# A change to a kernel

A Trainium2 kernel in Tile for eight cores. Each change is traced through the code before it is run; then its result is given, and at the end why.

## The inputs

From the reference program:

~~~python
D_MODEL = 1024
BATCH = 1
SEQ = 2048
DEPTH = 1
N_META = 16
SSM_WIDTH = D_MODEL // 2
SSM_GROUP = 16
SSM_GROUPS = SSM_WIDTH // SSM_GROUP
SSM_STATE = 64
MLSTM_WIDTH = D_MODEL // 2
MLSTM_HEADS = 4
MLSTM_HEAD_DIM = MLSTM_WIDTH // MLSTM_HEADS
MLSTM_CHUNK = 64
QK_CONV = 4
FFN_DIM = 2816
FFN_CONV = 3
NORM_EPS = 1e-6
PAD_LOG_INPUT_GATE = -1e4
IN_WIDTHS = (SSM_WIDTH, MLSTM_WIDTH, MLSTM_WIDTH, MLSTM_WIDTH, MLSTM_WIDTH, MLSTM_HEADS, MLSTM_HEADS, D_MODEL, D_MODEL)
IN_SPLITS = tuple(int(s) for s in np.cumsum(IN_WIDTHS)[:-1])
N_IN = int(sum(IN_WIDTHS))
kernel_name = 'hybrid_s5_mlstm_gated_trunk'
~~~

The reference program's inputs, by name, type and shape, before any split over the cores:

~~~text
x: bfloat16 [1, 2048, 1024]
meta_tokens: bfloat16 [16, 1024]
g_mix_pre: bfloat16 [1, 1024]
g_mix_post: bfloat16 [1, 1024]
w_in: bfloat16 [1, 1024, 4616]
b_gates: bfloat16 [1, 8]
ssm_lambda_re: bfloat16 [1, 32, 64]
ssm_lambda_im: bfloat16 [1, 32, 64]
ssm_b_re: bfloat16 [1, 32, 64, 16]
ssm_b_im: bfloat16 [1, 32, 64, 16]
ssm_c_re: bfloat16 [1, 32, 16, 64]
ssm_c_im: bfloat16 [1, 32, 16, 64]
ssm_d: bfloat16 [1, 32, 16]
ssm_log_dt: bfloat16 [1, 32]
w_ssm_glu: bfloat16 [1, 512, 512]
w_qk_conv: bfloat16 [1, 4, 1024]
b_qk_conv: bfloat16 [1, 1024]
g_head_norm: bfloat16 [1, 512]
w_branch_ssm: bfloat16 [1, 512, 1024]
w_branch_mlstm: bfloat16 [1, 512, 1024]
w_out: bfloat16 [1, 1024, 1024]
g_ffn_pre: bfloat16 [1, 1024]
g_ffn_post: bfloat16 [1, 1024]
w_ffn_gate: bfloat16 [1, 1024, 2816]
w_ffn_up: bfloat16 [1, 1024, 2816]
w_ffn_conv: bfloat16 [1, 3, 2816]
b_ffn_conv: bfloat16 [1, 2816]
w_ffn_down: bfloat16 [1, 2816, 1024]
~~~

## The kernel

This version passes the check below. Parts that the changes do not touch are left out, as marked.

~~~python
import math
from contextlib import ExitStack
import concourse.bass as bass
from concourse import mybir
BF = mybir.dt.bfloat16
F32 = mybir.dt.float32
I32 = mybir.dt.int32
ACT = mybir.ActivationFunctionType
ALU = mybir.AluOpType
AX = mybir.AxisListType
GROUPS = [list(range(8))]
MAGIC = 12582912.0
EPS = 1e-6
TWO_PI = 6.283185
QK_SCALE = 128 ** -0.5
TOK0 = 112
NT = 275
C_TAIL = 129
NTAIL = 258
HALVES = ((0, 130), (130, 128))
def input_shard_spec():
    return {}
def _window(ap, offset, dims):
    return bass.AP(ap.tensor, ap.offset + offset, [list(ap.ap[0])] + [list(d) for d in dims])
def kernel(tc, ins, outs):
    nc = tc.nc
    V, A, G, S, T = nc.vector, nc.scalar, nc.gpsimd, nc.sync, nc.tensor
# ... lines 28 to 31 left out
    persist = tc.tile_pool(name="persist", bufs=1)
    slabs = tc.tile_pool(name="slabs", bufs=8)
    psb = tc.psum_pool(name="psb", bufs=2)
    with persist as pp, slabs as wp, psb as ps:
        def bank(dtype=F32, n=512, name="bank", tag="b"):
            return ps.tile([128, n], dtype, tag=tag, name=name, bufs=4 if tag == "b" else 2)
        def slab(name):
            return wp.tile([128, 4096], BF, tag="slab", name=name)
        def hold(ins, after):
            if after is not None:
                tc.add_manual_dep(ins.ins, after.ins.name, mybir.DependencyInfo(mybir.DependencyClass.Sync, mybir.DependencyReason.DATA), reason="pace")
        def load_cols(src, c0, name, nk=8, n=512, after=None):
            t = slab(name)
            v = t[:, 0:nk * n].rearrange("p (k n) -> p k n", k=nk)
            hold(S.dma_start(out=v, in_=src[:, 0:nk, c0:c0 + n]), after)
            return v
        head_cm = tc.tile_pool(name="head", bufs=1)
        hp = head_cm.__enter__()
        st = rn = hp
        xin = st.tile([128, 4, 1024], BF, tag="early", name="xin")
        x0, x1, x2, gpre = xin[:, 0, :], xin[:, 1, :], xin[0:19, 2, :], xin[:, 3, :]
        xs = [x0, x1, x2]
        wgt = st.tile([128, 8, 8], BF, name="wgt")
        bg = st.tile([128, 8], BF, name="bg")
        cw_st = st.tile([40, 128], BF, name="cw_st")
        w_in = ins["w_in"][0].rearrange("(k p) n -> p k n", p=128)
        A.dma_start(out=x2[0:16, :], in_=ins["meta_tokens"][:, :])
        A.dma_start(out=gpre, in_=ins["g_mix_pre"][0].partition_broadcast(128))
        A.dma_start(out=wgt[:], in_=w_in[:, :, 2560:2568])
# ... lines 61 to 63 left out
        b_st = st.tile([64, 2, 4, 16], BF, name="b_st")
        for i, nm in enumerate(("ssm_b_re", "ssm_b_im")):
            S.dma_start(out=b_st[:, i], in_=ins[nm][0].rearrange("(m s) p h -> s p m h", s=8)[bass.ds(pid, 1), :, :, :].squeeze(0))
        d_st = st.tile([4, 16], BF, name="d_st")
        S.dma_start(out=d_st[:], in_=ins["ssm_d"][0].rearrange("(m s) h -> s m h", s=8)[bass.ds(pid, 1), :, :].squeeze(0))
        wk = load_cols(w_in, 1024, "wk")
        A.dma_start(out=bg[:], in_=ins["b_gates"][0].partition_broadcast(128))
        A.dma_start(out=cw_st[0:32, :], in_=ins["w_qk_conv"][0].rearrange("t (m p) -> (t m) p", p=128))
        ident = pp.tile([128, 128], BF, name="ident")
        identf = pp.tile([128, 128], F32, name="identf")
        onesr = pp.tile([128, 128], F32, name="onesr")
        V.memset(onesr[:], 1.0)
        G.affine_select(out=identf[:], in_=onesr[:], pattern=[[-1, 128]], compare_op=ALU.is_equal, fill=0.0, base=0, channel_multiplier=1)
        V.tensor_copy(ident[:], identf[:])
        triu = hp.tile([128, 128], F32, name="triu")
        G.affine_select(out=triu[:], in_=onesr[:], pattern=[[1, 128]], compare_op=ALU.is_ge, fill=0.0, base=0, channel_multiplier=-1)
        maskn = hp.tile([128, 128], BF, name="maskn")
        V.tensor_scalar(maskn[:], triu[:], 1.0, 1e30, op0=ALU.subtract, op1=ALU.mult)
        onesc = pp.tile([128, 2], F32, name="onesc")
        V.memset(onesc[:], 1.0)
        onesb = pp.tile([128, 1], BF, name="onesb")
        V.memset(onesb[:], 1.0)
        mhalf = pp.tile([128, 4], F32, name="mhalf")
        V.memset(mhalf[:], -0.5)
        m0t = st.tile([128, 8], F32, name="m0t")
        V.memset(m0t[:], 0.0)
        V.memset(m0t[:, 0:1], 1.0)
        m0 = st.tile([128, 1], F32, name="m0")
        V.tensor_copy(m0[:], m0t[:, bass.ds(pidv, 1)])
        m1 = st.tile([128, 1], F32, name="m1")
        V.tensor_scalar(m1[:], m0[:], -1.0, 1.0, op0=ALU.mult, op1=ALU.add)
        selc = hp.tile([96, 32], BF, name="selc")
        for b in range(3):
            V.tensor_copy(selc[32 * b:32 * b + 32, :], identf[32 * b:32 * b + 32, 32 * b:32 * b + 32])
        def rstd_pool(outt, ssq, n, eps):
            p, f = ssq.shape[0], ssq.shape[1]
            G.tensor_scalar(outt, ssq, 1.0 / n, eps, op0=ALU.mult, op1=ALU.add)
            return G.tensor_tensor(outt, outt, mhalf[0:p, 0:f], op=ALU.pow)
        lam_st = st.tile([4, 2, 64], BF, name="lam_st")
        for i, nm in enumerate(("ssm_lambda_re", "ssm_lambda_im")):
            G.dma_start(out=lam_st[:, i, :], in_=ins[nm][0].rearrange("(m s) p -> s m p", s=8)[bass.ds(pidg, 1), :, :].squeeze(0))
        ldt = st.tile([128, 4], BF, name="ldt")
# ... lines 106 to 109 left out
        c_st = st.tile([16, 2, 4, 64], BF, name="c_st")
# ... lines 111 to 113 left out
        fv_st = st.tile([108, 128], BF, name="fv_st")
# ... lines 115 to 119 left out
        gfpost = pp.tile([128, 1024], BF, name="gfpost")
        S.dma_start(out=gfpost[:], in_=ins["g_ffn_post"][0].partition_broadcast(128))
        wv = load_cols(w_in, 1536, "wv")
        lam_d = st.tile([4, 2, 2, 64], BF, name="lam_d")
# ... lines 124 to 127 left out
        lam = st.tile([128, 8], F32, name="lam")
        V.tensor_copy(lam[:], tp[:, 0:8])
        lre, lim = lam[:, 0:4], lam[:, 4:8]
        nl = st.tile([128, 33], F32, name="nl")
        nm_ = st.tile([128, 128], F32, name="nm_")
# ... lines 133 to 135 left out
        ph = st.tile([128, 2], F32, name="ph")
        sg = st.tile([128, 2], F32, name="sg")
# ... lines 138 to 140 left out
        sm = st.tile([128, 24, 4], F32, name="sm")
        def sc(i):
            return sm[:, i, :]
        dt, xx, th, tr, r_, T1, E1, mag, sn, cs, sh, nr, ni, den, zr, zi, t16, T16, r16, tmp, tmp2 = (sc(i) for i in range(21))
        A.activation(dt, ldt[:], ACT.Exp)
        V.tensor_tensor(xx, lre, dt, op=ALU.mult)
        V.tensor_tensor(th, lim, dt, op=ALU.mult)
        V.tensor_scalar(tr, th, 1.0 / (2 * math.pi), None, op0=ALU.mult)
        def frac(dst, src, tmpt, eng=V):
            eng.tensor_scalar(tmpt, src, MAGIC, MAGIC, op0=ALU.add, op1=ALU.subtract)
            eng.tensor_tensor(dst, src, tmpt, op=ALU.subtract)
        frac(tr, tr, r_)
        magr = st.tile([128, 4, 33], F32, name="magr")
        V.tensor_tensor(magr[:], xx.unsqueeze(2).to_broadcast([128, 4, 33]), nl[:].unsqueeze(1).to_broadcast([128, 4, 33]), op=ALU.mult)
        mexp = A.activation(magr[:], magr[:], ACT.Exp)
        A.activation(T1, xx, ACT.Tanh, scale=0.5)
        A.activation(T16, xx, ACT.Tanh, scale=8.0)
        hT = pp.tile([128, 8, 387], BF, name="hT")
        xT = pp.tile([128, 8, 275], BF, name="xT")
        V.memset(hT[:, :, 0:TOK0], 0.0)
        xna = st.tile([128, 3, 1024], BF, tag="xq", name="xna")
        rows = [128, 128, 19]
        hcol = [131, 259, 112]
        for i in range(3):
            r = rows[i]
            xn = xna[0:r, i, :]
            ssq = st.tile([r, 1], F32, tag=f"ssq{i}", name="ssq")
# ... lines 168 to 171 left out
            rs = st.tile([r, 1], F32, tag=f"rs{i}", name="rs")
# ... lines 173 to 183 left out
        pool_after.enter_context(tc.issue_after(g_last.ins))
        V.tensor_scalar(hT[:, :, 128:131], hT[:, :, 128:131], m1[:], None, op0=ALU.mult)
        v_last = V.scalar_tensor_tensor(hT[:, :, 128:131], hT[:, :, 125:128], m0[:], hT[:, :, 128:131], op0=ALU.mult, op1=ALU.add)
        tp = bank(BF, 1024)
        T.transpose(tp[:, 0:40], cw_st[:], ident[0:40, 0:40])
        cwf = hp.tile([128, 40], F32, name="cwf")
        V.tensor_copy(cwf[:], tp[:, 0:40])
        grecv = hp.tile([128, 8, 6], F32, name="grecv")
        krecv = hp.tile([128, 8, NT], BF, name="krecv")
        vrecv = hp.tile([128, 8, 195], BF, name="vrecv")
        qrecv = hp.tile([128, 8, NT], BF, name="qrecv")
        urecv = hp.tile([128, 8, 136], BF, name="urecv")
        ex_cm = tc.collective(replica_groups=GROUPS, shared_outs=[grecv[:], krecv[:], vrecv[:], qrecv[:], urecv[:]], sems=5)
        ex1 = ex_cm.__enter__()
        def exchange(cc, i, dst, src, pattern, **kw):
            inc = cc.remote_dma_broadcast_einops(dst, src, remote_sem=cc.sems[i], rearrange=pattern, **kw)
            cc.wait_inc(cc.sems[i], inc, acquire=[dst])
        gps = bank()
        tokc = [0, 131, 259]
# ... lines 203 to 205 left out
        gt = st.tile([128, 3, 8], F32, name="gt")
        V.tensor_tensor(gt[:], gps[:, 0:24].rearrange("p (i g) -> p i g", i=3), bg[:].unsqueeze(1).to_broadcast([128, 3, 8]), op=ALU.add)
        gsend = hp.tile([128, 4, 2, 3, 2], F32, name="gsend")
        fpre = gt[:, :, 4:8]
        ga_ = st.tile([128, 3, 4], F32, name="ga_")
        V.scalar_tensor_tensor(ga_[:], fpre, -1.0, fpre, op0=ALU.mult, op1=ALU.max)
        A.activation(ga_[:], ga_[:], ACT.Exp, scale=-1.0)
        with tc.issue_after(mexp.ins):
            ln = A.activation(ga_[:], ga_[:], ACT.Ln, bias=1.0)
        lf = st.tile([128, 3, 4], F32, name="lf")
        V.scalar_tensor_tensor(lf[:], fpre, 0.0, ga_[:], op0=ALU.min, op1=ALU.subtract)
        pm = st.tile([128, 1], F32, name="pm")
        G.affine_select(out=pm[:], in_=onesc[:, 0:1], pattern=[[0, 1]], compare_op=ALU.is_ge, fill=0.0, base=-112, channel_multiplier=1)
        pmb = st.tile([128, 1], F32, name="pmb")
        V.tensor_scalar(pmb[:], pm[:], 1.0, 1e4, op0=ALU.subtract, op1=ALU.mult)
        V.tensor_scalar(lf[:, 0, :], lf[:, 0, :], pm[:], None, op0=ALU.mult)
        V.tensor_scalar(gt[:, 0, 0:4], gt[:, 0, 0:4], pm[:], pmb[:], op0=ALU.mult, op1=ALU.add)
        for d in range(2):
            V.tensor_copy(gsend[:, :, d, :, 0], gt[:, :, 0:4].rearrange("p i h -> p h i"))
            V.tensor_copy(gsend[:, :, d, :, 1], lf[:].rearrange("p i h -> p h i"))
        exchange(ex1, 0, grecv[:], gsend[:].rearrange("p h d i g -> p (h d) (i g)"), "R p S c -> S p R c")
        after = ExitStack()
        for last in (a_last, v_last, g_last):
            after.enter_context(tc.issue_after(last.ins))
        tp = bank(BF, 1024, tag="s")
        c_d = st.tile([16, 2, 4, 2, 64], BF, name="c_d")
        for i in range(2):
            V.tensor_copy(c_d[:, i], c_st[:, i].unsqueeze(2).to_broadcast([16, 4, 2, 64]))
        d_rep = st.tile([4, 16, 8], BF, name="d_rep")
        V.tensor_copy(d_rep[:], d_st[:].unsqueeze(2).to_broadcast([4, 16, 8]))
        T.transpose(tp[:, 8:12], d_rep[:].rearrange("m h j -> m (h j)"), ident[0:4, 0:4])
        for i in range(2):
            for m in range(4):
                c0 = 64 + 64 * i + 16 * m
                T.transpose(tp[:, c0:c0 + 16], c_d[:, i, m].rearrange("h d p -> h (d p)"), ident[0:16, 0:16])
        dv = st.tile([128, 4], F32, name="dv")
        V.tensor_copy(dv[:], tp[:, 8:12])
        cc = st.tile([128, 2, 4, 16], F32, name="cc")
        V.tensor_copy(cc[:].rearrange("p i m h -> p (i m h)"), tp[:, 64:192])
        dup = st.tile([64, 2, 64], BF, name="dup")
        V.tensor_copy(dup[:], identf[0:64, 0:64].unsqueeze(1).to_broadcast([64, 2, 64]))
        bps = bank(tag="s")
        T.matmul(bps[:, 0:128], dup[:].rearrange("p d q -> p (d q)"), b_st[:].rearrange("p i m h -> p (i m h)"), start=True, stop=True)
        bb = st.tile([128, 2, 4, 16], F32, name="bb")
        V.tensor_copy(bb[:].rearrange("p i m h -> p (i m h)"), bps[:, 0:128])
        bre, bim = bb[:, 0], bb[:, 1]
        ang = st.tile([128, 4, 33], F32, name="ang")
        V.tensor_tensor(ang[:], tr.unsqueeze(2).to_broadcast([128, 4, 33]), nl[:].unsqueeze(1).to_broadcast([128, 4, 33]), op=ALU.mult)
        AB = st.tile([128, 2, 4, 33], F32, name="AB")
        ABt = st.tile([128, 2, 132], F32, name="ABt")
        ABf = AB[:].rearrange("p i m n -> p i (m n)")
        V.tensor_tensor(ABf, ang[:].rearrange("p m n -> p (m n)").unsqueeze(1).to_broadcast([128, 2, 132]), ph[:].unsqueeze(2).to_broadcast([128, 2, 132]), op=ALU.add)
        frac(ABf, ABf, ABt[:])
        V.tensor_scalar(t16, tr, 16.0, None, op0=ALU.mult)
        frac(t16, t16, r_)
        angm = st.tile([128, 4, 128], F32, tag="z1", name="angm")
        angt = st.tile([128, 4, 128], F32, tag="z2", name="angt")
        G.tensor_tensor(angm[:], t16.unsqueeze(2).to_broadcast([128, 4, 128]), nm_[:].unsqueeze(1).to_broadcast([128, 4, 128]), op=ALU.mult)
        frac(angm[:], angm[:], angt[:], G)
        tsin_ = hp.tile([128, 4, 128], F32, name="tsin")
        tcos_ = hp.tile([128, 4, 128], F32, name="tcos")
        after.close()
        for i in range(3):
# ... lines 269 to 271 left out
            for k in range(8):
                T.transpose(tpv[:, k, 0:r], xs[i][:, 128 * k:128 * k + 128], ident[0:r, 0:r])
            A.activation(xT[:, :, hcol[i] - 112:hcol[i] - 112 + r], tpv[:, :, 0:r], ACT.Copy)
        V.tensor_scalar(xT[:, :, 16:19], xT[:, :, 16:19], m1[:], None, op0=ALU.mult)
        V.scalar_tensor_tensor(xT[:, :, 16:19], xT[:, :, 13:16], m0[:], xT[:, :, 16:19], op0=ALU.mult, op1=ALU.add)
        tp = bank(BF, 1024, tag="f")
        T.transpose(tp[:, 0:108], fv_st[:], ident[0:108, 0:108])
        fcw = pp.tile([128, 108], F32, name="fcw")
# ... lines 280 to 283 left out
        def conv_silu(w, ch0, send, steps=None):
            first = None
            for h in range(4):
                b = bank()
                for k in range(8):
                    mm = pin(T.matmul(b[:, 0:278], w[:, k, 128 * h:128 * h + 128], hT[:, k, TOK0 - 3:TOK0 - 3 + 278], start=(k == 0), stop=(k == 7)))
                    first = first or mm
                m = ch0 + h
                acc = st.tile([128, NT], F32, tag="acc", bufs=2, name="acc")
                A.activation(acc[:], b[:, 0:NT], ACT.Identity, bias=cwf[:, 32 + m:33 + m], scale=cwf[:, m:m + 1])
                for tap in range(1, 4):
                    V.scalar_tensor_tensor(acc[:], b[:, tap:tap + NT], cwf[:, 8 * tap + m:8 * tap + m + 1], acc[:], op0=ALU.mult, op1=ALU.add)
                si = A.activation(send[:, 2 * h, :], acc[:], ACT.Silu)
                silus.append(si)
                si = A.activation(send[:, 2 * h + 1, :], acc[:], ACT.Silu)
                if steps is not None:
                    next(steps, None)
            return first, si
        ksend = hp.tile([128, 8, NT], BF, tag="qks", name="ksend")
        with tc.issue_after(ln.ins):
            first, ksilu = conv_silu(wk, 4, ksend)
        wq = load_cols(w_in, 512, "wq", after=first)
        after = ExitStack()
        for last in (silus[0], v_last):
            after.enter_context(tc.issue_after(last.ins))
        A.activation(sn, tr, ACT.Sin, scale=TWO_PI)
        A.activation(sh, tr, ACT.Sin, scale=TWO_PI / 2)
        A.activation(ABf, ABf, ACT.Sin, scale=TWO_PI)
# ... lines 312 to 316 left out
        for i in range(2):
            V.tensor_tensor(AB[:, i], AB[:, i], magr[:], op=ALU.mult)
        A0, B0 = AB[:, 0, :, 0:17], AB[:, 1, :, 0:17]
        A1, B1 = AB[:, 0, :, 17:33], AB[:, 1, :, 17:33]
        ccs = st.tile([128, 2, 4, 16], F32, name="ccs")
        V.tensor_scalar(ccs[:], cc[:], sg[:, 0:1], None, op0=ALU.mult)
        after.close()
        prods = []
        def outer(name, b1, q1, b2, q2, n, n0, op, eng, full=False):
            t = st.tile([128, 4, 2, 16, 8], BF, name=name)
            ta = st.tile([128, 4, 16, n], BF, tag=f"outa{n}", name="ta")
            tb = st.tile([128, 4, 16, n], BF, tag=f"outb{n}", name="tb")
            sh_ = [128, 4, 16, n]
            eng.tensor_tensor(ta[:], b1.unsqueeze(3).to_broadcast(sh_), q1.unsqueeze(2).to_broadcast(sh_), op=ALU.mult)
            prods.append(eng.tensor_tensor(tb[:], b2.unsqueeze(3).to_broadcast(sh_), q2.unsqueeze(2).to_broadcast(sh_), op=ALU.mult))
            for hf in range(2):
                s0 = n0 + 8 * hf
                V.tensor_tensor(t[:, :, hf], ta[:, :, :, s0:s0 + 8], tb[:, :, :, s0:s0 + 8], op=op)
            if not full:
                return t
            tf = st.tile([128, 4, 16, 16], BF, name=name + "f")
            V.tensor_tensor(tf[:], ta[:, :, :, 0:16], tb[:, :, :, 0:16], op=op)
            return t, tf
        Gs = outer("Gs", cc[:, 0], B0, cc[:, 1], A0, 17, 1, ALU.subtract, G)
        with tc.issue_after(prods[-1].ins):
            exchange(ex1, 1, krecv[:], ksend[:], "R p S c -> S p R c")
        vsend = hp.tile([128, 8, 3, 65], BF, name="vsend")
        G.memset(vsend[:, :, :, 64:65], 1.0)
        for i in range(3):
            b = bank()
            for k in range(8):
                mm = pin(T.matmul(b[:, 0:512], hT[:, k, tokc[i]:tokc[i] + 128], wv[:, k, :], start=(k == 0), stop=(k == 7)))
                if i == k == 0:
                    wu = load_cols(w_in, 0, "wu", after=mm)
            A.activation(vsend[:, :, i, 0:64], b[:].rearrange("p (s d) -> p s d", s=8), ACT.Copy)
        exchange(ex1, 2, vrecv[:], vsend[:].rearrange("p s i d -> p s (i d)"), "R p S c -> S p R c")
        with tc.issue_after(ex1.triggers[-1].ins):
            GL, Gt = outer("GL", ccs[:, 0], A0, ccs[:, 1], B0, 17, 1, ALU.add, G, full=True)
        ex = rn.tile([128, 4, 17], F32, name="ex")
        Wl = rn.tile([128, 17], F32, name="Wl")
        Ms = rn.tile([96, 128], BF, name="Ms")
        G.memset(Ms[:], 0.0)
        def scans():
            gr = grecv[:].rearrange("p r (i g) -> p r i g", g=2)
            Lf = rn.tile([128, 17], F32, name="Lf")
            Wi = rn.tile([128, 17], F32, name="Wi")
            V.tensor_copy(Lf[:, 0:1], gr[:, 0, 0:1, 1])
            V.tensor_copy(Lf[:, 1:17].rearrange("p (r i) -> p r i", r=8), gr[:, :, 1:3, 1])
            V.tensor_copy(Wi[:, 0:1], gr[:, 0, 0:1, 0])
            V.tensor_copy(Wi[:, 1:17].rearrange("p (r i) -> p r i", r=8), gr[:, :, 1:3, 0])
            Lex = rn.tile([128, 17], F32, name="Lex")
            V.memset(Lex[:, 0:1], 0.0)
            V.tensor_tensor_scan(Lex[:, 1:17], onesr[:, 0:16], Lf[:, 0:16], 0.0, op0=ALU.mult, op1=ALU.add)
            gb = bank(tag="s")
            fps, wtp, cmp_, mpp, mbp, mtp = gb[:, 0:17], gb[0:17, 32:160], gb[0:1, 160:177], gb[0:17, 192:193], gb[:, 200:218], gb[:, 224:241]
            pin(T.matmul(fps, triu[:], Lf[:], start=True, stop=False))
            pin(T.matmul(fps, onesr[:], Lex[:], start=False, stop=True))
            yield
            Fc = rn.tile([128, 17], F32, name="Fc")
            V.tensor_copy(Fc[:], fps)
            Wc = rn.tile([128, 17], F32, name="Wc")
            V.tensor_tensor(Wc[:], Wi[:], Fc[:], op=ALU.subtract)
            pin(T.transpose(wtp, Wc[:], identf[:]))
            yield
            cm = rn.tile([17, 128], F32, name="cm")
            V.tensor_tensor_scan(cm[:], onesr[0:17, :], wtp, 0.0, op0=ALU.mult, op1=ALU.max)
            pin(T.matmul(cmp_, cm[:, 127:128], identf[0:17, 0:17], start=True, stop=True))
            yield
            Mr = rn.tile([1, 18], F32, name="Mr")
            V.memset(Mr[:, 0:1], 0.0)
            V.tensor_tensor_scan(Mr[:, 1:18], onesr[0:1, 0:17], cmp_, 0.0, op0=ALU.mult, op1=ALU.max)
            pin(T.matmul(mpp, Mr[:, 0:17], onesr[0:1, 0:1], start=True, stop=True))
            pin(T.matmul(mbp, onesr[0:1, :], Mr[:, :], start=True, stop=True))
            yield
            Mt = rn.tile([17, 128], F32, name="Mt")
            mpc = rn.tile([17, 1], F32, name="mpc")
            V.tensor_copy(mpc[:], mpp)
            V.tensor_scalar(Mt[:], cm[:], mpc[:], -1.0, op0=ALU.max, op1=ALU.mult)
            pin(T.transpose(mtp, Mt[:], identf[0:17, 0:17]))
            yield
            mr1 = rn.tile([17, 128], F32, name="mr1")
            V.tensor_copy(Ms[0:17, :], Mt[:])
            V.tensor_tensor(mr1[:], Mt[:], Ms[0:17, :], op=ALU.subtract)
            V.tensor_copy(Ms[32:49, :], mr1[:])
            mr2 = rn.tile([17, 128], F32, name="mr2")
            V.tensor_tensor(mr2[:], mr1[:], Ms[32:49, :], op=ALU.subtract)
            V.tensor_copy(Ms[64:81, :], mr2[:])
            Mb = rn.tile([128, 18], F32, name="Mb")
            V.tensor_copy(Mb[:], mbp)
            nMt = rn.tile([128, 17], F32, name="nMt")
            V.tensor_copy(nMt[:], mtp)
            V.tensor_scalar(Wl[:], Wc[:], math.log(QK_SCALE), None, op0=ALU.add)
            V.tensor_tensor(ex[:, 0], Wl[:], Mb[:, 1:18], op=ALU.subtract)
            V.tensor_tensor(ex[:, 1], Mb[:, 0:17], Mb[:, 1:18], op=ALU.subtract)
            V.tensor_tensor(ex[:, 2], nMt[:], Mb[:, 0:17], op=ALU.add)
            V.tensor_tensor(ex[:, 3], nMt[:], Fc[:], op=ALU.subtract)
            yield
        steps = scans()
        next(steps)
        qsend = hp.tile([128, 8, NT], BF, tag="xq", name="qsend")
        first, qsilu = conv_silu(wq, 0, qsend, steps)
        wo = load_cols(w_in, 2048, "wo", after=first)
        wgg = []
        exchange(ex1, 3, qrecv[:], qsend[:], "R p S c -> S p R c")
        usend = hp.tile([128, 8, 4, 34], BF, name="usend")
        for m in range(4):
            b = bank()
            for k in range(8):
                mm = pin(T.matmul(b[:, 0:NT], wu[:, k, 128 * m:128 * m + 128], hT[:, k, TOK0:TOK0 + NT], start=(k == 0), stop=(k == 7)))
                if m == k == 0:
                    wgg.append(load_cols(w_in, 2568, "wgg", after=mm))
            A.activation(usend[:, :, m, 0:2], b[:, 0:16].rearrange("p (c j) -> p j c", j=8), ACT.Copy)
            A.activation(usend[:, :, m, 2:34], b[:, 19:275].rearrange("p (c j) -> p j c", j=8), ACT.Copy)
            next(steps, None)
        exchange(ex1, 4, urecv[:], usend[:].rearrange("p j m c -> p j (m c)"), "R (S a) j c -> S (a j) R c")
        ex_cm.__exit__(None, None, None)
        after = ExitStack()
        after.enter_context(tc.issue_after(v_last.ins))
        V.tensor_scalar(tmp, T1, -1.0, 1.0, op0=ALU.mult, op1=ALU.add)
        V.reciprocal(tmp, tmp)
        V.scalar_tensor_tensor(E1, T1, 2.0, tmp, op0=ALU.mult, op1=ALU.mult)
        V.tensor_scalar(mag, E1, 1.0, None, op0=ALU.add)
        V.tensor_scalar(tmp, T16, -1.0, 1.0, op0=ALU.mult, op1=ALU.add)
        V.reciprocal(tmp, tmp)
        V.scalar_tensor_tensor(r16, T16, 1.0, tmp, op0=ALU.add, op1=ALU.mult)
        V.tensor_tensor(tmp, sh, sh, op=ALU.mult)
        V.tensor_scalar(cs, tmp, -2.0, 1.0, op0=ALU.mult, op1=ALU.add)
        V.tensor_tensor(nr, E1, cs, op=ALU.mult)
        V.scalar_tensor_tensor(nr, tmp, -2.0, nr, op0=ALU.mult, op1=ALU.add)
        V.tensor_tensor(ni, mag, sn, op=ALU.mult)
        V.tensor_tensor(den, lre, lre, op=ALU.mult)
        V.tensor_tensor(tmp, lim, lim, op=ALU.mult)
        V.tensor_tensor(den, den, tmp, op=ALU.add)
        V.reciprocal(den, den)
        V.tensor_tensor(zr, nr, lre, op=ALU.mult)
        V.tensor_tensor(tmp, ni, lim, op=ALU.mult)
        V.tensor_tensor(zr, zr, tmp, op=ALU.add)
        V.tensor_tensor(zr, zr, den, op=ALU.mult)
        V.tensor_tensor(zi, ni, lre, op=ALU.mult)
        V.tensor_tensor(tmp, nr, lim, op=ALU.mult)
        V.tensor_tensor(zi, zi, tmp, op=ALU.subtract)
        V.tensor_tensor(zi, zi, den, op=ALU.mult)
        bbr = st.tile([128, 4, 16], F32, name="bbr")
        bbi = st.tile([128, 4, 16], F32, name="bbi")
        t64 = st.tile([128, 4, 16], F32, name="t64")
        def bz(z):
            return z.unsqueeze(2).to_broadcast([128, 4, 16])
        V.tensor_tensor(bbr[:], bre, bz(zr), op=ALU.mult)
        V.tensor_tensor(t64[:], bim, bz(zi), op=ALU.mult)
        V.tensor_tensor(bbr[:], bbr[:], t64[:], op=ALU.subtract)
        V.tensor_tensor(bbi[:], bim, bz(zr), op=ALU.mult)
        V.tensor_tensor(t64[:], bre, bz(zi), op=ALU.mult)
        V.tensor_tensor(bbi[:], bbi[:], t64[:], op=ALU.add)
        after.close()
        so = pp.tile([128, 4, NTAIL], BF, name="so")
        sga = pp.tile([128, 8, NTAIL], BF, name="sga")
        sgb = pp.tile([128, 8, NTAIL], BF, name="sgb")
# ... lines 474 to 495 left out
        fl = filler()
        def fill(n):
            for _ in range(n):
                next(fl, None)
        with tc.issue_after(qsilu.ins), tc.issue_after(lsin.ins):
            A.activation(ex[:], ex[:], ACT.Exp)
        def vch(c):
            r, i = (0, 0) if c == 0 else ((c - 1) // 2, 1 + (c - 1) % 2)
            return vrecv[:, r, 65 * i:65 * i + 65]
        kmeta = rn.tile([128, 128], BF, name="kmeta")
        qmeta = rn.tile([128, 128], BF, name="qmeta")
        G.memset(kmeta[:, 0:112], 0.0)
        G.memset(qmeta[:, 0:112], 0.0)
        V.tensor_copy(kmeta[:, 112:128], krecv[:, 0, 0:16])
        def qkch(t, meta, c):
            if c == 0:
                return meta[:]
            r, i = (c - 1) // 2, (c - 1) % 2
            return t[:, r, 19 + 128 * i:147 + 128 * i]
        kw = rn.tile([128, 16, 128], BF, tag="zk", bufs=2, name="kw")
        Cst = rn.tile([128, 17, 65], F32, name="Cst")
        Cbf = rn.tile([128, 17, 65], BF, name="Cbf")
        Dm = rn.tile([128, 17, 128], BF, tag="zk", bufs=2, name="Dm")
        Pm = Dm
        hb = rn.tile([128, 17, 64], BF, name="hb")
        Uc = rn.tile([128, 4, 258], BF, name="Uc")
        def k_weighted(g0):
            b = bank(BF, 1024)
            for c in range(g0, g0 + 8):
                pin(T.transpose(b[:, 128 * (c - g0):128 * (c - g0) + 128], qkch(krecv, kmeta, c), ident[:]))
            V.tensor_tensor(kw[:, g0:g0 + 8, :], b[:].rearrange("p (c e) -> p c e", c=8), ex[:, 0, g0:g0 + 8].unsqueeze(2).to_broadcast([128, 8, 128]), op=ALU.mult)
        def decay(g0):
            n = min(4, 17 - g0)
            b = bank()
            for c in range(g0, g0 + n):
                o = b[:, 128 * (c - g0):128 * (c - g0) + 128]
                pin(T.matmul(o, selc[:, c:c + 1].to_broadcast([96, 128]), Ms[:], start=True, stop=False))
                pin(T.matmul(o, ident[:], maskn[:], start=False, stop=True))
            for c in range(g0, g0 + n):
                with tc.issue_after(qsilu.ins), tc.issue_after(lsin.ins):
                    A.activation(Dm[:, c, :], b[:, 128 * (c - g0):128 * (c - g0) + 128], ACT.Exp, bias=Wl[:, c:c + 1])
        def state(g0):
            n = min(6, 16 - g0)
            b = bank()
            for c in range(g0, g0 + n):
                pin(T.matmul(b[:, 65 * (c - g0):65 * (c - g0) + 65], kw[:, c, :], vch(c), start=True, stop=True))
            for c in range(g0, g0 + n):
                src = b[:, 65 * (c - g0):65 * (c - g0) + 65]
                if c == 0:
                    V.tensor_copy(Cst[:, 1], src)
                else:
                    V.scalar_tensor_tensor(Cst[:, c + 1], Cst[:, c], ex[:, 1, c:c + 1], src, op0=ALU.mult, op1=ALU.add)
            A.activation(Cbf[:, g0 + 1:g0 + n + 1], Cst[:, g0 + 1:g0 + n + 1], ACT.Copy)
        def scores(g0):
            n = min(4, 17 - g0)
            b2 = bank()
            for c in range(g0, g0 + n):
                pin(T.matmul(b2[:, 128 * (c - g0):128 * (c - g0) + 128], qkch(krecv, kmeta, c), qkch(qrecv, qmeta, c), start=True, stop=True))
            V.tensor_tensor(Pm[:, g0:g0 + n, :], b2[:, 0:128 * n].rearrange("p (c t) -> p c t", c=n), Dm[:, g0:g0 + n, :], op=ALU.mult)
        def outputs(g0):
            n = min(6, 17 - g0)
            bn = bank()
            bi = bank()
            for c in range(g0, g0 + n):
                pin(T.matmul(bn[:, 65 * (c - g0):65 * (c - g0) + 65], Pm[:, c, :], vch(c), start=True, stop=True))
                if c > 0:
                    pin(T.matmul(bi[:, 65 * (c - g0):65 * (c - g0) + 65], qkch(qrecv, qmeta, c), Cbf[:, c, :], start=True, stop=True))
            num = rn.tile([128, 6, 65], F32, tag="num", bufs=2, name="num")
            f = 1 if g0 == 0 else 0
            if f:
                V.tensor_copy(num[:, 0, :], bn[:, 0:65])
            for c in range(g0 + f, g0 + n):
                A.activation(num[:, c - g0, :], bi[:, 65 * (c - g0):65 * (c - g0) + 65], ACT.Copy, scale=ex[:, 2, c:c + 1])
            V.tensor_tensor(num[:, f:n, :], num[:, f:n, :], bn[:, 65 * f:65 * n].rearrange("p (c d) -> p c d", d=65), op=ALU.add)
            dn = rn.tile([128, 6], F32, tag="dn", bufs=2, name="dn")
            V.scalar_tensor_tensor(dn[:, 0:n], num[:, 0:n, 64], -1.0, num[:, 0:n, 64], op0=ALU.mult, op1=ALU.max)
            V.tensor_tensor(dn[:, 0:n], dn[:, 0:n], ex[:, 3, g0:g0 + n], op=ALU.max)
            V.reciprocal(dn[:, 0:n], dn[:, 0:n])
            V.tensor_tensor(hb[:, g0:g0 + n, :], num[:, 0:n, 0:64], dn[:, 0:n].unsqueeze(2).to_broadcast([128, n, 64]), op=ALU.mult)
        z1 = rn.tile([128, 4, 128], F32, tag="z1", name="z1")
        z2 = rn.tile([128, 4, 128], F32, tag="z2", name="z2")
        Yc = rn.tile([128, 4, 128], BF, name="Yc")
        Ys = rn.tile([128, 4, 128], BF, name="Ys")
        ylin = rn.tile([128, 258, 4], BF, name="ylin")
        def ssm_in():
            ur = urecv[:].rearrange("p r (m c) -> p r m c", m=4)
            V.tensor_copy(Uc[:, :, 0:2], ur[:, 0, :, 0:2])
            for m in range(4):
                V.tensor_copy(Uc[:, m, 2:258].rearrange("p (r c) -> p r c", r=8), ur[:, :, m, 2:34])
            pa = bank()
            pb = bank()
            for (pt, W) in ((pa, WA), (pb, WB)):
                for m in range(4):
                    o = pt[:, 128 * m:128 * m + 128]
                    pin(T.matmul(o, W[:, m, 0, :], Uc[:, m, 0:256:2], start=True, stop=False))
                    pin(T.matmul(o, W[:, m, 1, :], Uc[:, m, 1:257:2], start=False, stop=True))
            V.tensor_tensor(z1[:], pa[:].rearrange("p (m c) -> p m c", m=4), tcos, op=ALU.mult)
            V.tensor_tensor(z2[:], pb[:].rearrange("p (m c) -> p m c", m=4), tsin, op=ALU.mult)
            V.tensor_tensor(z1[:], z1[:], z2[:], op=ALU.add)
            for m in range(4):
                V.tensor_tensor_scan(z2[:, m, :], r16[:, m:m + 1].to_broadcast([128, 128]), z1[:, m, :], 0.0, op0=ALU.mult, op1=ALU.add)
            V.tensor_tensor(Yc[:], z2[:], tcos, op=ALU.mult)
            V.tensor_tensor(Ys[:], z2[:], tsin, op=ALU.mult)
        def ssm_out(ms):
            for m in ms:
                b = bank()
                lo, hi = b[:, 0:129], b[:, 129:258]
                pin(T.matmul(lo, T00[:, m], Uc[:, m, 0:258:2], start=True, stop=False))
                T.matmul(lo[:, 1:129], GL[:, m, 0].rearrange("p h t -> p (h t)"), Yc[:, m], start=False, stop=False)
                T.matmul(lo[:, 1:129], Gs[:, m, 0].rearrange("p h t -> p (h t)"), Ys[:, m], start=False, stop=True)
                T.matmul(hi, T10[:, m], Uc[:, m, 0:258:2], start=True, stop=False)
                T.matmul(hi, T00[:, m], Uc[:, m, 1:258:2], start=False, stop=False)
                T.matmul(hi[:, 1:129], GL[:, m, 1].rearrange("p h t -> p (h t)"), Yc[:, m], start=False, stop=False)
                pin(T.matmul(hi[:, 1:129], Gs[:, m, 1].rearrange("p h t -> p (h t)"), Ys[:, m], start=False, stop=True))
                A.activation(ylin[:, :, m].rearrange("p (c f) -> p f c", f=2), b[:, 0:258].rearrange("p (f c) -> p f c", f=2), ACT.Copy)
        fill(3)
        k_weighted(0)
        decay(0)
        k_weighted(8)
        decay(4)
        fill(1)
        state(0)
        state(6)
        state(12)
        Wt = outer("Wt", bbr[:], A1, bbi[:], B1, 16, 0, ALU.add, V)
        WA = hp.tile([128, 4, 2, 128], BF, name="WA")
        WB = hp.tile([128, 4, 2, 128], BF, name="WB")
        wps = bank(BF, 1024, tag="s")
        for m in range(4):
            for jh in range(2):
                i = 2 * m + jh
                T.transpose(wps[:, 128 * i:128 * i + 128], Wt[:, m, jh].rearrange("p h j -> p (h j)"), ident[:])
        wv4 = wps[:].rearrange("p (m j q) -> p m j q", m=4, j=2)
        A.activation(WA[:], wv4, ACT.Copy)
        A.activation(WB[:, :, :, 0:64], wv4[:, :, :, 64:128], ACT.Copy)
        A.activation(WB[:, :, :, 64:128], wv4[:, :, :, 0:64], ACT.Copy)
        Zb = st.tile([128, 4, 8, 16, 8], BF, tag="early", name="Zb")
        G.memset(Zb[:], 0.0)
        for (lo, src) in ((0, bbr), (64, bbi)):
            zz = Zb[lo:lo + 64]
            dst = bass.AP(zz.tensor, zz.offset, [list(zz.ap[0]), [1024, 4], [129, 8], [8, 16]])
            V.tensor_copy(dst, src[lo:lo + 64].unsqueeze(2).to_broadcast([64, 4, 8, 16]))
        T00 = hp.tile([128, 4, 128], BF, name="T00")
        T10 = hp.tile([128, 4, 128], BF, name="T10")
        for m in range(4):
# ... lines 641 to 643 left out
            for j in range(8):
                lz = Zb[:, m, j].rearrange("p h j -> p (h j)")
                T.matmul(k0[:, :, j:8], lz, Gt[:, m, :, 0:8 - j], start=(j == 0), stop=(j == 7))
            for j in range(8):
                lz = Zb[:, m, j].rearrange("p h j -> p (h j)")
                T.matmul(k1[:], lz, Gt[:, m, :, 8 - j:16 - j], start=(j == 0), stop=(j == 7))
            V.scalar_tensor_tensor(T00[:, m], identf[:], dv[:, m:m + 1], kb[:, 0:128], op0=ALU.mult, op1=ALU.add)
            A.activation(T10[:, m], kb[:, 128:256], ACT.Copy)
        V.tensor_copy(qmeta[:, 112:128], qrecv[:, 0, 0:16])
        fill(2)
        scores(0)
        decay(8)
        scores(4)
        decay(12)
        fill(1)
        scores(8)
        outputs(0)
        decay(16)
        fill(1)
        scores(12)
        scores(16)
        outputs(6)
        fill(1)
        outputs(12)
        ssm_in()
        fill(5)
        ssm_out(range(0, 2))
        fill(1)
        ssm_out(range(2, 4))
        fill(20)
        wglu, wa, wb = wbr
        pool_after.close()
        hrecv = pp.tile([128, 8, 192], BF, name="hrecv")
        yrecv = pp.tile([128, 8, 132], BF, name="yrecv")
# ... lines 678 to 680 left out
        exchange(ex2, 1, yrecv[:], _window(ylin[:], 4, [[128, 8], [1, 132]]), "R (a t) S c -> S (R a) t c", sizes={"t": 8})
        ex_cm.__exit__(None, None, None)
        head_cm.__exit__(None, None, None)
        tail_cm = tc.tile_pool(name="tail", bufs=1, reuse_waits="tile")
        tl = tail_cm.__enter__()
        def rsqrt_v(y, x):
            p, f = x.shape[0], x.shape[1]
            t = tl.tile([128, 16], F32, tag="rsq_t", bufs=2, name="rsq_t")[0:p, 0:f]
            V.tensor_scalar(t.bitcast(I32), x.bitcast(I32), 1, None, op0=ALU.logical_shift_right)
            V.tensor_scalar(y.bitcast(I32), t.bitcast(I32), -1.0, 1597463007.0, op0=ALU.mult, op1=ALU.add)
            for _ in range(3):
                V.tensor_tensor(t, y, y, op=ALU.mult)
                V.tensor_tensor(t, t, x, op=ALU.mult)
                V.tensor_scalar(t, t, -0.5, 1.5, op0=ALU.mult, op1=ALU.add)
                V.tensor_tensor(y, y, t, op=ALU.mult)
        hsq = tl.tile([128, 8, 192], BF, name="hsq")
        V.tensor_tensor(hsq[:], hrecv[:], hrecv[:], op=ALU.mult)
        hs2 = tl.tile([128, 4, 192], BF, name="hs2")
        V.tensor_tensor(hs2[:], hsq[:, 0::2, :], hsq[:, 1::2, :], op=ALU.add)
        hss = tl.tile([128, 12], F32, name="hss")
        V.tensor_reduce(hss[:], hs2[:].rearrange("p h (i d) -> p (h i) d", d=64), axis=AX.X, op=ALU.add)
        hrs = tl.tile([128, 12], F32, name="hrs")
        V.tensor_scalar(hss[:], hss[:], 1.0 / 128, EPS, op0=ALU.mult, op1=ALU.add)
        rsqrt_v(hrs[:], hss[:])
        yb = tl.tile([128, 4, NTAIL], BF, name="yb")
        hrv = hrs[:].rearrange("p (h i) -> p h i", i=3)
        for i in (1, 0, 2):
# ... lines 708 to 710 left out
            for h in range(4):
                dg = tl.tile([128, 128], BF, tag="dg", bufs=4, name="dg")
                V.tensor_scalar(dg[lo:128, 0:n], ident[lo:128, lo:128], hrv[lo:128, h, i:i + 1], None, op0=ALU.mult)
                for d in range(2):
                    T.matmul(b[64 * d:64 * d + 64, n * h:n * h + n], hrecv[lo:128, 2 * h + d, 64 * i:64 * i + 64], dg[lo:128, 0:n], start=True, stop=True,
                             **({"tile_position": (96, 64 * d)} if i == 0 else {}))
            if i == 0:
# ... lines 718 to 721 left out
        ya = tl.tile([128, 4, 264], BF, name="ya")
# ... lines 723 to 725 left out
        ya2 = tl.tile([128, 4, NTAIL], BF, name="ya2")
        for m in range(4):
# ... lines 728 to 733 left out
            th_ = tl.tile([128, NTAIL], BF, tag="th", bufs=2, name="th_")
            A.activation(th_[:], b[:, 0:NTAIL], ACT.Tanh, scale=0.5)
            V.scalar_tensor_tensor(ya2[:, m, :], th_[:], 1.0, ya[:, m, 6:264], op0=ALU.add, op1=ALU.mult)
        mg = tl.tile([128, 8, NTAIL], BF, name="mg")
        yg = tl.tile([128, 8, NTAIL], BF, name="yg")
        ysq = tl.tile([128, 8, NTAIL], BF, name="ysq")
        h1 = tl.tile([128, 8, NTAIL], BF, name="h1")
        h1g = tl.tile([128, 8, NTAIL], BF, name="h1g")
        h2T = tl.tile([128, 8, NTAIL], BF, name="h2T")
        MG = ((0, 3), (3, 3), (6, 2))
        def row_rstd(src, c0, n, eps, name):
# ... lines 745 to 752 left out
            sv = tl.tile([128, 2], F32, tag="rr_s", bufs=2, name="rr_s")
# ... lines 754 to 759 left out
            r = tl.tile([128, 130], BF, tag="rr_r", bufs=2, name=name)
            V.tensor_copy(r[:, 0:n], rb[:, 0:n])
            return r[:, 0:n]
        def merge(c0, n):
            for m0_, nm in MG:
# ... lines 765 to 770 left out
                t1 = tl.tile([128, 3, 130], BF, tag="mg1", bufs=2, name="t1")
                t2 = tl.tile([128, 3, 130], BF, tag="mg2", bufs=2, name="t2")
# ... lines 773 to 775 left out
        def outproj(c0, n):
            for m0_, nm in MG:
                b = bank(tag="s")
                for i in range(nm):
                    m = m0_ + i
                    for k in range(8):
                        T.matmul(b[:, n * i:n * i + n], wout[m // 4][:, k, 128 * (m % 4):128 * (m % 4) + 128], mg[:, k, c0:c0 + n], start=(k == 0), stop=(k == 7))
                A.activation(ysq[:, m0_:m0_ + nm, c0:c0 + n], b[:, 0:nm * n].rearrange("p (m t) -> p m t", m=nm), ACT.Square)
                for i in range(nm):
                    m = m0_ + i
                    A.activation(yg[:, m, c0:c0 + n], b[:, n * i:n * i + n], ACT.Copy, scale=gpostc[:, m:m + 1])
# ... lines 787 to 806 left out
        act = tl.tile([128, 22, 256], BF, name="act")
# ... lines 808 to 810 left out
        def ffn_w(m):
            while len(fw) <= m // 4:
                c0 = 512 * len(fw)
                n = min(512, 2816 - c0)
                fw.append((load_cols(wg_d, c0, "wgs", n=n), load_cols(wu_d, c0, "wus", n=n)))
            return fw[m // 4]
        def ffn(m, c0, n):
# ... lines 818 to 829 left out
            cv = tl.tile([128, 256], F32, tag="cv", bufs=2, name="cv")
# ... lines 831 to 833 left out
            ge = tl.tile([128, 256], BF, tag="ge", bufs=2, name="ge")
# ... lines 835 to 841 left out
        for tt in range(2):
# ... lines 843 to 845 left out
            t = tl.tile([128, 1024], BF, name=f"h1t{tt}")
# ... lines 847 to 859 left out
        gats = [tl.tile([128, 8, 1024], BF, name=f"gat{tt}") for tt in range(2)]
# ... lines 861 to 863 left out
        for tt in range(2):
# ... lines 865 to 868 left out
            sq = tl.tile([128, 1024], BF, tag="sqt", bufs=2, name="sqf")
            ss = tl.tile([128, 4], F32, tag="sst", bufs=3, name="ssf")
# ... lines 871 to 874 left out
            fin = tl.tile([128, 1024], BF, tag="fin", name="fin", bufs=2)
            fo = tl.tile([128, 1024], BF, tag="fo", bufs=2, name="fo")
# ... lines 877 to 891 left out
~~~

## The check

Each version is built for the chip and then run in the instruction-level simulator with its race detector on. The run must end, and the outputs must be finite and agree with the reference within bounds. A version can fail by a data race, a semaphore race, a deadlock, NaN or inf, wrong values, a read of memory that it has not written, or a refusal by the build. The simulator fills memory that was never written with NaN and refuses most reads of bytes that still belong to an earlier tile. Tile gives a tile its slot at its first write; tiles of one tag take their slots in the order in which the code first writes them, while other ready work may be reordered; a deadlock over slots is found when the kernel is built.

## Change 1, to the kernel above

~~~diff
--- before.py
+++ after.py
@@ -228,7 +228,7 @@
         for last in (a_last, v_last, g_last):
             after.enter_context(tc.issue_after(last.ins))
         tp = bank(BF, 1024, tag="s")
-        c_d = st.tile([16, 2, 4, 2, 64], BF, name="c_d")
+        c_d = st.tile([16, 2, 4, 2, 64], BF, tag="cu", name="c_d")
         for i in range(2):
             V.tensor_copy(c_d[:, i], c_st[:, i].unsqueeze(2).to_broadcast([16, 4, 2, 64]))
         d_rep = st.tile([4, 16, 8], BF, name="d_rep")
@@ -252,7 +252,7 @@
         ang = st.tile([128, 4, 33], F32, name="ang")
         V.tensor_tensor(ang[:], tr.unsqueeze(2).to_broadcast([128, 4, 33]), nl[:].unsqueeze(1).to_broadcast([128, 4, 33]), op=ALU.mult)
         AB = st.tile([128, 2, 4, 33], F32, name="AB")
-        ABt = st.tile([128, 2, 132], F32, name="ABt")
+        ABt = st.tile([128, 2, 132], F32, tag="ay", name="ABt")
         ABf = AB[:].rearrange("p i m n -> p i (m n)")
         V.tensor_tensor(ABf, ang[:].rearrange("p m n -> p (m n)").unsqueeze(1).to_broadcast([128, 2, 132]), ph[:].unsqueeze(2).to_broadcast([128, 2, 132]), op=ALU.add)
         frac(ABf, ABf, ABt[:])
@@ -292,16 +292,16 @@
                 acc = st.tile([128, NT], F32, tag="acc", bufs=2, name="acc")
                 A.activation(acc[:], b[:, 0:NT], ACT.Identity, bias=cwf[:, 32 + m:33 + m], scale=cwf[:, m:m + 1])
                 for tap in range(1, 4):
-                    V.scalar_tensor_tensor(acc[:], b[:, tap:tap + NT], cwf[:, 8 * tap + m:8 * tap + m + 1], acc[:], op0=ALU.mult, op1=ALU.add)
+                    vs = V.scalar_tensor_tensor(acc[:], b[:, tap:tap + NT], cwf[:, 8 * tap + m:8 * tap + m + 1], acc[:], op0=ALU.mult, op1=ALU.add)
                 si = A.activation(send[:, 2 * h, :], acc[:], ACT.Silu)
                 silus.append(si)
                 si = A.activation(send[:, 2 * h + 1, :], acc[:], ACT.Silu)
-                if steps is not None:
+                if steps is not None and h > 0:
                     next(steps, None)
-            return first, si
+            return first, si, vs
         ksend = hp.tile([128, 8, NT], BF, tag="qks", name="ksend")
         with tc.issue_after(ln.ins):
-            first, ksilu = conv_silu(wk, 4, ksend)
+            first, ksilu, kconv = conv_silu(wk, 4, ksend)
         wq = load_cols(w_in, 512, "wq", after=first)
         after = ExitStack()
         for last in (silus[0], v_last):
@@ -322,22 +322,20 @@
         V.tensor_scalar(ccs[:], cc[:], sg[:, 0:1], None, op0=ALU.mult)
         after.close()
         prods = []
-        def outer(name, b1, q1, b2, q2, n, n0, op, eng, full=False):
-            t = st.tile([128, 4, 2, 16, 8], BF, name=name)
-            ta = st.tile([128, 4, 16, n], BF, tag=f"outa{n}", name="ta")
-            tb = st.tile([128, 4, 16, n], BF, tag=f"outb{n}", name="tb")
+        def products(b1, q1, b2, q2, n, eng, tag):
             sh_ = [128, 4, 16, n]
+            ta = st.tile(sh_, BF, name="ta" + tag)
+            tb = st.tile(sh_, BF, name="tb" + tag)
             eng.tensor_tensor(ta[:], b1.unsqueeze(3).to_broadcast(sh_), q1.unsqueeze(2).to_broadcast(sh_), op=ALU.mult)
             prods.append(eng.tensor_tensor(tb[:], b2.unsqueeze(3).to_broadcast(sh_), q2.unsqueeze(2).to_broadcast(sh_), op=ALU.mult))
+            return ta, tb
+        def blocks(name, ta, tb, n0, op):
+            t = st.tile([128, 4, 2, 16, 8], BF, name=name)
             for hf in range(2):
                 s0 = n0 + 8 * hf
                 V.tensor_tensor(t[:, :, hf], ta[:, :, :, s0:s0 + 8], tb[:, :, :, s0:s0 + 8], op=op)
-            if not full:
-                return t
-            tf = st.tile([128, 4, 16, 16], BF, name=name + "f")
-            V.tensor_tensor(tf[:], ta[:, :, :, 0:16], tb[:, :, :, 0:16], op=op)
-            return t, tf
-        Gs = outer("Gs", cc[:, 0], B0, cc[:, 1], A0, 17, 1, ALU.subtract, G)
+            return t
+        pGs = products(cc[:, 0], B0, cc[:, 1], A0, 17, G, "s")
         with tc.issue_after(prods[-1].ins):
             exchange(ex1, 1, krecv[:], ksend[:], "R p S c -> S p R c")
         vsend = hp.tile([128, 8, 3, 65], BF, name="vsend")
@@ -351,7 +349,7 @@
             A.activation(vsend[:, :, i, 0:64], b[:].rearrange("p (s d) -> p s d", s=8), ACT.Copy)
         exchange(ex1, 2, vrecv[:], vsend[:].rearrange("p s i d -> p s (i d)"), "R p S c -> S p R c")
         with tc.issue_after(ex1.triggers[-1].ins):
-            GL, Gt = outer("GL", ccs[:, 0], A0, ccs[:, 1], B0, 17, 1, ALU.add, G, full=True)
+            pGL = products(ccs[:, 0], A0, ccs[:, 1], B0, 17, G, "l")
         ex = rn.tile([128, 4, 17], F32, name="ex")
         Wl = rn.tile([128, 17], F32, name="Wl")
         Ms = rn.tile([96, 128], BF, name="Ms")
@@ -378,7 +376,7 @@
             V.tensor_tensor(Wc[:], Wi[:], Fc[:], op=ALU.subtract)
             pin(T.transpose(wtp, Wc[:], identf[:]))
             yield
-            cm = rn.tile([17, 128], F32, name="cm")
+            cm = rn.tile([17, 128], F32, tag="cm", name="cm")
             V.tensor_tensor_scan(cm[:], onesr[0:17, :], wtp, 0.0, op0=ALU.mult, op1=ALU.max)
             pin(T.matmul(cmp_, cm[:, 127:128], identf[0:17, 0:17], start=True, stop=True))
             yield
@@ -398,7 +396,7 @@
             V.tensor_copy(Ms[0:17, :], Mt[:])
             V.tensor_tensor(mr1[:], Mt[:], Ms[0:17, :], op=ALU.subtract)
             V.tensor_copy(Ms[32:49, :], mr1[:])
-            mr2 = rn.tile([17, 128], F32, name="mr2")
+            mr2 = rn.tile([17, 128], F32, tag="cm", name="mr2")
             V.tensor_tensor(mr2[:], mr1[:], Ms[32:49, :], op=ALU.subtract)
             V.tensor_copy(Ms[64:81, :], mr2[:])
             Mb = rn.tile([128, 18], F32, name="Mb")
@@ -412,9 +410,8 @@
             V.tensor_tensor(ex[:, 3], nMt[:], Fc[:], op=ALU.subtract)
             yield
         steps = scans()
-        next(steps)
         qsend = hp.tile([128, 8, NT], BF, tag="xq", name="qsend")
-        first, qsilu = conv_silu(wq, 0, qsend, steps)
+        first, qsilu, qconv = conv_silu(wq, 0, qsend, steps)
         wo = load_cols(w_in, 2048, "wo", after=first)
         wgg = []
         exchange(ex1, 3, qrecv[:], qsend[:], "R p S c -> S p R c")
@@ -506,7 +503,7 @@
         qmeta = rn.tile([128, 128], BF, name="qmeta")
         G.memset(kmeta[:, 0:112], 0.0)
         G.memset(qmeta[:, 0:112], 0.0)
-        V.tensor_copy(kmeta[:, 112:128], krecv[:, 0, 0:16])
+        A.activation(kmeta[:, 112:128], krecv[:, 0, 0:16], ACT.Copy)
         def qkch(t, meta, c):
             if c == 0:
                 return meta[:]
@@ -518,7 +515,7 @@
         Dm = rn.tile([128, 17, 128], BF, tag="zk", bufs=2, name="Dm")
         Pm = Dm
         hb = rn.tile([128, 17, 64], BF, name="hb")
-        Uc = rn.tile([128, 4, 258], BF, name="Uc")
+        Uc = rn.tile([128, 4, 258], BF, tag="cu", name="Uc")
         def k_weighted(g0):
             b = bank(BF, 1024)
             for c in range(g0, g0 + 8):
@@ -575,7 +572,7 @@
         z1 = rn.tile([128, 4, 128], F32, tag="z1", name="z1")
         z2 = rn.tile([128, 4, 128], F32, tag="z2", name="z2")
         Yc = rn.tile([128, 4, 128], BF, name="Yc")
-        Ys = rn.tile([128, 4, 128], BF, name="Ys")
+        Ys = rn.tile([128, 4, 128], BF, tag="ay", name="Ys")
         ylin = rn.tile([128, 258, 4], BF, name="ylin")
         def ssm_in():
             ur = urecv[:].rearrange("p r (m c) -> p r m c", m=4)
@@ -608,16 +605,28 @@
                 T.matmul(hi[:, 1:129], GL[:, m, 1].rearrange("p h t -> p (h t)"), Yc[:, m], start=False, stop=False)
                 pin(T.matmul(hi[:, 1:129], Gs[:, m, 1].rearrange("p h t -> p (h t)"), Ys[:, m], start=False, stop=True))
                 A.activation(ylin[:, :, m].rearrange("p (c f) -> p f c", f=2), b[:, 0:258].rearrange("p (f c) -> p f c", f=2), ACT.Copy)
-        fill(3)
         k_weighted(0)
+        k_weighted(8)
         decay(0)
-        k_weighted(8)
         decay(4)
-        fill(1)
+        fill(2)
         state(0)
         state(6)
         state(12)
-        Wt = outer("Wt", bbr[:], A1, bbi[:], B1, 16, 0, ALU.add, V)
+        fill(1)
+        A.activation(qmeta[:, 112:128], qrecv[:, 0, 0:16], ACT.Copy)
+        scores(0)
+        scores(4)
+        with tc.issue_after(qconv.ins):
+            pW = products(bbr[:], A1, bbi[:], B1, 16, V, "w")
+            Wt = blocks("Wt", *pW, 0, ALU.add)
+            Gt = st.tile([128, 4, 16, 16], BF, name="Gt")
+            V.tensor_tensor(Gt[:], pGL[0][:, :, :, 0:16], pGL[1][:, :, :, 0:16], op=ALU.add)
+            GL = blocks("GL", *pGL, 1, ALU.add)
+            Gs = blocks("Gs", *pGs, 1, ALU.subtract)
+        decay(8)
+        scores(8)
+        fill(1)
         WA = hp.tile([128, 4, 2, 128], BF, name="WA")
         WB = hp.tile([128, 4, 2, 128], BF, name="WB")
         wps = bank(BF, 1024, tag="s")
@@ -649,26 +658,19 @@
                 T.matmul(k1[:], lz, Gt[:, m, :, 8 - j:16 - j], start=(j == 0), stop=(j == 7))
             V.scalar_tensor_tensor(T00[:, m], identf[:], dv[:, m:m + 1], kb[:, 0:128], op0=ALU.mult, op1=ALU.add)
             A.activation(T10[:, m], kb[:, 128:256], ACT.Copy)
-        V.tensor_copy(qmeta[:, 112:128], qrecv[:, 0, 0:16])
-        fill(2)
-        scores(0)
-        decay(8)
-        scores(4)
+        A.activation(qmeta[:, 112:128], qrecv[:, 0, 0:16], ACT.Copy)
         decay(12)
+        scores(12)
+        decay(16)
+        scores(16)
+        ssm_in()
+        outputs(0)
         fill(1)
-        scores(8)
-        outputs(0)
-        decay(16)
-        fill(1)
-        scores(12)
-        scores(16)
         outputs(6)
         fill(1)
         outputs(12)
-        ssm_in()
-        fill(5)
+        fill(1)
         ssm_out(range(0, 2))
-        fill(1)
         ssm_out(range(2, 4))
         fill(20)
         wglu, wa, wb = wbr
~~~

### Trace

1. Hunks in order.
 - c_d gets tag "cu".
 - ABt gets tag "ay".
 - conv_silu keeps the last tap instruction as `vs`, advances `steps` only for h > 0, and returns three values; the wk caller unpacks three.
 - `outer` is split into `products` (tiles ta*, tb*) and `blocks` (tile t). Gs and GL now run only products on GpSimd at their old places.
 - cm and mr2 share tag "cm".
 - `next(steps)` before the q convolution goes, and the wq caller unpacks three values.
 - The kmeta copy moves from VectorE to ScalarE.
 - Uc gets tag "cu", Ys gets tag "ay".
 - The main phase is reordered: both k_weighted calls first, scores(0), scores(4), scores(8) earlier, blocks for Wt, Gt, GL, Gs after scores(4), ssm_in before outputs, fewer fills, and the qmeta copy on ScalarE twice.

2. Tag "cu", pool hp (st and rn are hp), one slot. c_d is 2·4·2·64·2 = 2048 B per partition; Uc is 4·258·2 = 2064 B. c_d is written by two `V.tensor_copy(c_d[:, i], ...)` and read last by the eight transposes `c_d[:, i, m].rearrange(...)`. Those transposes depend on nothing from Uc. Uc is first written in ssm_in, `V.tensor_copy(Uc[:, :, 0:2], ...)`, far later. Does c_d have only 16 partitions against 128? An allocation reserves its bytes across all partitions and the slot is sized to the larger tile. The release of c_d precedes Uc and closes no circle.

3. Tag "ay": ABt 2·132·4 = 1056 B, Ys 4·128·2 = 1024 B. ABt's printed use is `frac(ABf, ABf, ABt[:])`. Ys is written by `V.tensor_tensor(Ys[:], z2[:], tsin, ...)` in ssm_in. Lines 312 to 316 are left out; a reader there would still precede Ys in program order.

4. Tag "cm": both tiles are [17,128] F32, 512 B. cm's readers are the cmp_ matmul and `V.tensor_scalar(Mt[:], cm[:], mpc[:], ...)`. mr2's first write is `V.tensor_tensor(mr2[:], mr1[:], Ms[32:49, :], ...)`, which depends on mr1, hence on Mt, hence on the last reader of cm. The handover follows the data flow itself.

5. Does `scans()` still finish? It has six yields: after the fps pair, wtp, cmp_, mpp/mbp, mtp, and the end. The conv calls next at h = 1, 2, 3, giving segments 1, 2, 3. The u loop calls it at m = 0, 1, 2, 3: segments 4, 5, 6, and then exhaustion, swallowed by `next(steps, None)`. The sixth segment holds `V.tensor_tensor(ex[:, 3], ...)` and the Ms writes, so ex, Wl and Ms are all written before `A.activation(ex[:], ex[:], ACT.Exp)`. Seven calls cover six segments.

6. The scan bank gb, tag "s", now opens at h = 1 instead of before h = 0, and closes by the sixth segment. Between those points the printed code opens no other "s" bank; conv and u use tag "b". Its fps pair is a start/stop group that completes before wtp writes other columns, and nothing accumulates across the later start clears. Reads of fps via Fc follow the matmuls through Tile's tracking.

7. products: shape `sh_` = [128, 4, 16, n]. Are ta and tb of the three calls one slot by variable name? The passing `outer` made `t = st.tile(..., name=name)` three times in a bufs=1 pool while Gs, GL and Wt all lived on to later matmuls, so an explicit name decides the tag. Thus tas, tal and taw, and likewise the tb tiles, are separate. This matters because pGs is read after pGL is written: blocks("Gs") runs last. Its bytes are untouched by pGL.

8. Space. Before: two tiles of 4·16·17·2 = 2176 B shared by Gs and GL, two of 2048 B for Wt. Now: four of 2176 and two of 2048, so +4352 B. Gt replaces GLf at 2048 B each. Shared tags give back 2048 (c_d), 1024 (the Ys/ABt pair) and 512 (cm/mr2), 3584 B. Net +768 B per partition. The total is not formed here; some lines are left out of the print. The refusal risk therefore stays open but small.

9. Indices of blocks. Wt: n0 = 0, slices 0:8 and 8:16 of 16, as before. GL and Gs: n0 = 1, slices 1:9 and 9:17 of 17. Gt takes 0:16 with add, the same as the old tf. Signs stay: Gs subtract, GL add, Wt add. prods[-1] right after pGs is still the GpSimd tb product used by the k exchange.

10. Definitions before use. Wt is written before the wps transposes; Gt before the k0/k1 matmuls; GL and Gs before ssm_out, whose closure looks the names up at call time. `qconv` is a VectorE instruction from the q conv, so `issue_after(qconv.ins)` adds edges from earlier to later on VectorE: no cycle. bbr and bbi are computed before this block.

11. kmeta: `A.activation(kmeta[:, 112:128], krecv[:, 0, 0:16], ACT.Copy)`, SBUF bf16 to SBUF bf16, legal on ScalarE. krecv's arrival is attached by `acquire=[dst]` and the collective is exited earlier. Can ScalarE waiting there block peers? The k data needs only each core's ksend, produced by earlier ScalarE work, so no cross-core circle forms. Columns 0:112 come from the GpSimd memset, and k_weighted(0) reads both parts.

12. qmeta is copied twice. The first copy precedes scores(0), the only reader with c = 0; in outputs(0) the `if c > 0` skips it. The second writes equal bytes, and its write-after-read against the scores(0) matmul is ordered by Tile. It is redundant, and the values agree.

13. Order of Dm. decay(0), decay(4) write 0..7 before scores(0) and scores(4) multiply in place; decay(8) then scores(8); decay(12), scores(12); decay(16), scores(16). outputs(0) reads 0..5, outputs(6) 6..11, outputs(12) 12..16, all scored. kw and Dm share "zk" with bufs=2, one slot each. state(0), (6), (12) read kw 0..15 after both k_weighted calls, and fill Cst and Cbf 1..16 before outputs.

14. "b" banks, four slots. Both k_weighted banks free on a VectorE multiply by ex; decay banks free on ScalarE Exp; scores banks free on VectorE after Dm is already written. At ssm_in: scores(16), pa, pb, then bn and bi of outputs(0) wait for older slots, whose readers need no later matmul. pa needs WA and pb needs WB, which come from wps (tag "s") and ScalarE copies before. T00 and T10 precede ssm_out. No slot waits on its own successor.

15. Fills: 2+1+1+1+1+1 = 7, then 20, against 15 and 20. The filler is left out; so, sga and sgb suggest 4+8+8 = 20 units, which the final call alone would drain before `wglu, wa, wb = wbr`. Its exact step count is not printed.

16. Weighing. No printed access loses its writer or its order. The riskiest new access is blocks("Gs") reading pGs late, closed by the separate names "ta" + tag. What remains is the 768 B of growth and the unseen filler. The forecast is a pass.

Verdict before the run: it passes the check (chance of passing: 84 in 100).

### Result

The version passed the check.

## Why change 1 passed

A near version read memory that it had not written, or went out of bounds:

~~~text
concourse.bass_interp.WorkerFailure: Worker process crashed during simulation: 2 (exit code 1), 3 (exit code 1), 4 (exit code 1), 5 (exit code 1), 6 (exit code 1), 7 (exit code 1), 8 (exit code 1)
Worker 2 raised RuntimeError: Attempt to read data for sbuf tensor qmeta_731 (id: 118) accessed memory that's partially uninitialized
(The other workers' errors are in this exception's `raised`, and on stderr.)
~~~

From that version to this one:

~~~diff
--- before.py
+++ after.py
@@ -615,4 +615,5 @@
         state(12)
         fill(1)
+        A.activation(qmeta[:, 112:128], qrecv[:, 0, 0:16], ACT.Copy)
         scores(0)
         scores(4)
~~~

The riskiest move is `scores(0)`, which now stands well above its old place. It builds chunk 0 with `qkch(qrecv, qmeta, c)`, and for c == 0 that returns all 128 columns of `qmeta`. `G.memset(qmeta[:, 0:112], 0.0)` fills 112 of them. The other 16 come only from the copy of `qrecv[:, 0, 0:16]`.

The line that keeps this right is the first `A.activation(qmeta[:, 112:128], qrecv[:, 0, 0:16], ACT.Copy)`, directly above `scores(0)`. The matmul's read then has a traced writer to wait for. In turn the copy waits for the peers' q data, because `acquire=[dst]` makes this core's later reads of `qrecv` wait for the announced count.

The near version differs by that line alone. Its only copy stood after `T10`, later in the code than `scores(0)`, so nothing made the read wait for it. The message calls `qmeta_731` "partially uninitialized", which fits 112 written columns and 16 unwritten. It does not name the reader; in the printed code the only reader of `qmeta` is the chunk 0 matmul.

The deciding rule, which this pair of runs bears out, is that dependencies follow the order in which the code is written: a copy written after a read cannot be what that read waits for. The passing kernel had `V.tensor_copy(qmeta[:, 112:128], qrecv[:, 0, 0:16])` before `scores(0)`.

On a chip. No chip run of this version is shown, and a pass in the simulator leaves that open.

The trace in hindsight. The forecast was right. Step 12 decided it: it put the first copy before `scores(0)`, named that as the only reader with c = 0, and found the second copy writes equal bytes. Step 16 instead ranks `blocks("Gs")` as the riskiest access, while the near run failed on `qmeta`.

Step 11 is false in "needs only each core's ksend": `exchange(ex1, 1, ...)` also stands under `tc.issue_after(prods[-1].ins)`, behind the GpSimd product. Its conclusion holds, since that product's ScalarE inputs come earlier too.

Recounted and correct: 768 B net growth, seven calls for six segments, fills 7 against 15. Steps 3, 8 and 15 rested on left-out lines; the pass settles their doubts on space, the `ABt` slot and the filler.

To carry over. When a consumer is moved earlier, list every partial writer of each tile it reads and check that each stands above it in the code; a memset of some columns does not cover the columns that a separate copy fills.
